# A change to a kernel

A Trainium2 kernel in raw Bass. Each change is traced through the code before it is run; then its result is given, and at the end why.

## The inputs

From the reference program:

~~~python
D_MODEL = 1024
BATCH = 1
SEQ = 2048
DEPTH = 1
DEC_BATCH = 8
DEC_SEQ = 1
PAST_LEN = 2048
PAGE_SIZE = 128
HEAD_DIM_A = 64
N_HEADS_A = D_MODEL // 128
N_KV_A = N_HEADS_A // 4
GROUP_A = N_HEADS_A // N_KV_A
WIDTH_A = N_HEADS_A * HEAD_DIM_A
WINDOW = 128
BLOCK_Q = 128
ROT_DIM = HEAD_DIM_A // 4
ROPE_THETA = 500000.0
HEAD_DIM_B = 128
N_HEADS_B = D_MODEL // 256
WIDTH_B = N_HEADS_B * HEAD_DIM_B
CHUNK_B = 64
EPS = 1e-6
PROJ_SIZES = [WIDTH_A, N_KV_A * HEAD_DIM_A, N_KV_A * HEAD_DIM_A, WIDTH_A,
              WIDTH_B, WIDTH_B, WIDTH_B, WIDTH_B]
D_IN = sum(PROJ_SIZES)
SPLIT_POINTS = [int(s) for s in np.cumsum(PROJ_SIZES)[:-1]]
kernel_name = 'hybrid_swa_sink_hgrn2_gated_merge_adaln_step'
_drawn_inputs = setup_inputs
def setup_inputs(seed: int = 0) -> dict:
    key = jax.random.key(seed)
    ks = jax.random.split(key, 24)
    f32 = jnp.float32
    nrm = lambda k, shape, s: jax.random.normal(k, shape, f32) * s
    D = D_MODEL
    return {
        'x_prompt': nrm(ks[0], (BATCH, SEQ, D), 1.0),
        'x_sample': nrm(ks[1], (DEC_BATCH, DEC_SEQ, D), 1.0),
        'cache_win_k': nrm(ks[2], (DEPTH, DEC_BATCH, WINDOW, N_KV_A, HEAD_DIM_A), 1.0),
        'cache_win_v': nrm(ks[3], (DEPTH, DEC_BATCH, WINDOW, N_KV_A, HEAD_DIM_A), 1.0),
        'state_hgrn': nrm(ks[4], (DEPTH, DEC_BATCH, N_HEADS_B, HEAD_DIM_B, HEAD_DIM_B), 0.3),
        'c_prompt': nrm(ks[5], (BATCH, D), 1.0),
        'c_sample': nrm(ks[6], (DEC_BATCH, D), 1.0),
        'w_ada': nrm(ks[7], (DEPTH, D, 3 * D), 0.5 * D ** -0.5),
        'b_ada': nrm(ks[8], (DEPTH, 3 * D), 0.02),
        'norm_g': 1.0 + nrm(ks[9], (DEPTH, D), 0.05),
        'w_in': nrm(ks[10], (DEPTH, D, D_IN), D ** -0.5),
        'q_norm_g': 1.0 + nrm(ks[11], (DEPTH, HEAD_DIM_A), 0.05),
        'k_norm_g': 1.0 + nrm(ks[12], (DEPTH, HEAD_DIM_A), 0.05),
        'sinks': nrm(ks[13], (DEPTH, N_HEADS_A), 0.5),
        'lb_logits': nrm(ks[14], (DEPTH + 1, WIDTH_B), 0.5),
        'o_norm_g': 1.0 + nrm(ks[15], (DEPTH, HEAD_DIM_B), 0.05),
        'w_merge': nrm(ks[16], (DEPTH, D, 2 * D), D ** -0.5),
        'b_merge': nrm(ks[17], (DEPTH, 2 * D), 0.1),
        'w_proj_a': nrm(ks[18], (DEPTH, WIDTH_A, D), WIDTH_A ** -0.5),
        'w_proj_b': nrm(ks[19], (DEPTH, WIDTH_B, D), WIDTH_B ** -0.5),
        'w_out': nrm(ks[20], (DEPTH, D, D), D ** -0.5),
    }
def setup_inputs(seed=0):
    import zlib
    import numpy as np
    out = dict(_drawn_inputs(seed))
    spreads = {}
    factors = {'q_norm_g': 27.185, 'sinks': 200.0, 'o_norm_g': 5.297, 'b_merge': 6.126}
    for name, (base, spread) in spreads.items():
        noise = np.random.default_rng([zlib.crc32(name.encode()), seed]).standard_normal(out[name].shape)
        drawn = base * np.exp(spread * noise) if base else spread * noise
        out[name] = __import__('jax').numpy.asarray(drawn.astype(out[name].dtype))
    for name, factor in factors.items():
        out[name] = (out[name] * factor).astype(out[name].dtype)
    return out
~~~

## The kernel

This version passes the check below. Parts that the changes do not touch are left out, as marked.

~~~python
import numpy as np
import concourse.bass as bass
from concourse import mybir
from contextlib import ExitStack
F32, F32R, I32, U8 = mybir.dt.float32, mybir.dt.float32r, mybir.dt.int32, mybir.dt.uint8
ALU, ACT, AX = mybir.AluOpType, mybir.ActivationFunctionType, mybir.AxisListType
D, SEQ, NS = 1024, 2048, 8
TB, NIT = 512, 4
P, KT, NT = 128, D // 128, TB // 128
HB = 4
DH, G, M4 = 64, 2, 4
EPS = 1e-6
NEG = -1e30
C_QA, C_KA, C_VA, C_ZA, C_QB, C_FB, C_IB, C_ZB = 0, 512, 640, 768, 1280, 1792, 2304, 2816
V_ADA, V_NG, V_BM, V_LB0, V_LB1, V_OG, NV = 0, 24, 32, 48, 52, 56, 57
def _merges():
    out = [(c, j) for j in range(4) for c in ("ga", "gb")]
# ... lines 18 to 31 stand in the diff
NB = len(BLOCKS)
BIX = {u: n for n, u in enumerate(BLOCKS)}
NSLOT, NRAW = 6, 3
SLOT = [n % NSLOT for n in range(22)] + [4, 5, 0, 1]
SLOT[18:22] = [0, 1, 2, 3]
SLOT += [(3 + n) % NSLOT for n in range(24)] + [3, 4, 5, 0, 1, 2, 3, 4]
def unit_blocks(u):
    kind, j = UNITS[u]
    if kind == "A":
        return [BIX[("q", m)] for m in range(3)]
    if kind == "B":
        return [BIX[("q", 3)], BIX[("k", 0)], BIX[("v", 0)]]
    if kind == "ib":
        return [BIX[("ib", h)] for h in range(4)]
    if kind in OUT_COLS:
        c, n = OUT_COLS[kind]
        return [BIX[("out", c + i)] for i in range(n)]
    return [BIX[("pa" if kind == "pb" else kind, j)]]
FIRST_UNIT, FINAL_UNIT = {}, {}
for _u in range(NU):
# ... lines 52 to 73 stand in the diff
    SPOT.append(_spot)
    HOLDER.append(_holder.get(SLOT[_b], -1))
    ATTACH.setdefault(_spot, []).append(_n)
    _holder[SLOT[_b]] = _it * NU + FINAL_UNIT[_b]
    if (_n, _b) in [(_n, b) for g in GROUPS.get(_it, []) for b in g]:
        _prev = max(_prev + .5, _spot + 1, NU + 29.5 if _it else 0)
        if _n in EARLY:
            _prev = EARLY[_n]
        if kind == "out":
            _prev = NU + OUT_AT[j]
        BURST_AT[_n] = _prev
        assert kind in ("q", "k", "v", "out") or _prev < _it * NU + FIRST_UNIT[_b] + (1 if _n in EARLY else 0), (_n, _prev)
SIDE, USES, BANK, PARTS = {}, {b: [] for b in ("XA", "XB", "XC", "XD")}, {}, {}
def put(it, u, hf, task, a, bank=None, key=None):
    SIDE.setdefault((it, u, hf), []).append((task, a, bank, key or (it, task, a)))
for _t in range(NT):
# ... lines 90 to 104 stand in the diff
                _s = BURST_AT[it * NB + _b] - it * NU
                put(it, int(_s), int(2 * _s) % 2, "bu", _b, "XD", (it, "sg", _n))
# ... lines 107 to 116 stand in the diff
        if _n < 8:
            at_half(it, S_AT[_n], "S", _n, "XA")
        if _n >= 1:
            at_half(it, S_AT[_n] + 1, "PV", _n - 1, "XB")
        if _n < 8:
# ... lines 122 to 135 stand in the diff
        put(it, 50, 1, "rstd", 0)
        for _t in range(NT):
            put(it, (55, 56, 60, 62)[_t], 1, "sx_", _t)
            put(it, (57, 59, 62, 64)[_t], 1, "xT", _t, "XB" if _t % 2 else "XA")
            put(it, (58, 60, 63, 65)[_t], 0, "hh", _t)
    if it == 0:
        for _n in range(11):
            _s = SAMPLE_SLOT[(0, _n)] + 1
            put(0, int(_s), int(2 * _s) % 2, "sy" if _n in (0, 1, 5) else "sx", _n, "XC")
        put(0, 9, 0, "sQ", 0, "XC")
        for _r in range(2):
            _u = (43, 52)[_r]
            put(0, _u, 0, "sT", _r, "XC"), put(0, _u + 1, 1, "sS", _r, "XC"), put(0, _u + 3, 0, "snorm", _r)
            put(0, _u + 4, 1, "sP", _r, "XC"), put(0, _u + 6, 0, "sO", _r, "XC")
    if it == 1:
        for _b in range(NS):
            put(1, _b, 0, "vB", _b, "XD")
            put(1, _b + 1, 0, "so", _b, "XC", (1, "so", 0))
        put(1, 9, 0, "soss", 0, "XC")
        for _n in range(6):
# ... lines 156 to 160 left out
for it in range(NIT):
# ... lines 162 to 188 left out
class Eng:
# ... lines 190 to 192 left out
    def wait_ge(self, name, n):
        if n > self.seen.get(name, 0):
            self.e.wait_ge(self.sems[name], n)
            self.seen[name] = n
    def done(self, ins, name=None, at=None, by=1):
        name = name or self.own
        self.n[name] = self.n.get(name, 0) + by
        ins.then_inc(self.sems[name], by)
        self.at = (name, at or self.n[name])
    def settle(self):
        self.wait_ge(*self.at)
    def unit_full(self, it, u):
        self.wait_ge(f"D{u % 2}_full", (it * NU + u) // 2 + 1)
    def unit_left(self, it, kind, j):
        u = UIX[(kind, j)]
        self.wait_ge(f"D{u % 2}_free", (it * NU + u) // 2 + 1)
    def leave(self, ins, it, u):
        self.done(ins, f"D{u % 2}_free", (it * NU + u) // 2 + 1)
    def full(self, *key):
        self.wait_ge(f"{BANK[key]}_full", USE[key] + 1)
    def freed(self, *key):
        self.wait_ge(f"{BANK[key]}_free", USE[key] + 1)
    def free(self, ins, *key):
        self.done(ins, f"{BANK[key]}_free", USE[key] + 1)
def build(nc, A, O):
    ctx = ExitStack()
    with ctx:
# ... lines 220 to 224 left out
        rope = sb("rope", [P, SEQ // P + 1, 24])
        misc = sb("misc", [P, 11])
        sel, gm = misc[:, 0:9], misc[:, 9:11]
        gain4 = sb("gain4", [P, 4, DH])
# ... lines 229 to 236 left out
        idle = sb("idle", [P, 1])
# ... lines 238 to 240 left out
        kbuf = sb("kbuf", [P, NT, 2 * DH])
# ... lines 242 to 247 left out
        grow = R1[:, 0:D]
# ... lines 249 to 256 left out
        qa, q3 = (yf[:, :, c:c + w].rearrange("p s (n d) -> p s n d", d=DH) for c, w in ((0, 384), (384, 128)))
        acc = sb("acc_t", [P, TB])
# ... lines 259 to 261 left out
        qkS, vS, ibS = rowsS[:, 0:640], rowsS[:, 640:768], rowsS[:, 768:1280]
# ... lines 263 to 266 left out
        sq_in = ibS[:, 0:256]
# ... lines 268 to 288 left out
        y_hi, y_lo = sb("y_hi_t", [P, KT, TB], F32R), sb("y_lo_t", [P, KT, TB], F32R)
# ... lines 290 to 296 left out
            a = sm[:, start[0]:start[0] + n]
            start[0] += n
            return a
        mx, negm, esk, rsum, rden = (small(4) for _ in range(5))
# ... lines 301 to 307 stand in the diff
        sS = sb("smS", [P, 704])
        def part(n, start=[0]):
            a = sS[:, start[0]:start[0] + n]
# ... lines 311 to 315 left out
        qz = qz_o.rearrange("p (b g m) -> p b g m", b=NS, g=G)
        oT = qz_o.rearrange("p (k b) -> p k b", b=NS)
        oww = pTs.rearrange("p (h b) -> p h b", b=NS)
        sq8, sqa, sqb, sqc = (part(10)[0:8] for _ in range(4))
        tS = part(64).rearrange("p (h b) -> p h b", b=NS)
        pb = {}
        for b, w in (("D0", 512), ("D1", 512), ("XA", 1024), ("XB", 1024), ("XC", 512), ("XD", 512)):
            pb[b] = ctx.enter_context(nc.psum_tensor(f"ps_{b}", [P, w], F32))
        XA, XB, XC, XD = (pb[b] for b in ("XA", "XB", "XC", "XD"))
        S = {n: ctx.enter_context(nc.semaphore("s_" + n)) for n in SEMS}
        def flat(t, n):
# ... lines 327 to 333 stand in the diff
        xs_row = R3[0:8, :]
        bg = R1[:, D:2 * D]
        lm_in = acc[:, 0:80]
        w_in, w_merge = A["w_in"][0], A["w_merge"][0]
        w_pa, w_pb, w_out = A["w_proj_a"][0], A["w_proj_b"][0], A["w_out"][0]
        x, xs = A["x_prompt"][0], A["x_sample"][:, 0, :]
        def block_dmas(n):
            kind, j = BLOCKS[n % NB]
            dst = w_raw[:, n % NRAW]
            if kind in ("q", "za"):
                c = (C_QA if kind == "q" else C_ZA) + DH * j
                return [(dst[:, :, DH * g:DH * g + DH],
                         w_in[:, c + 256 * g:c + 256 * g + DH].rearrange("(k p) c -> p k c", p=P))
                        for g in range(G)]
            if kind == "pa":
                cs = slice(P * j, P * j + P)
                return [(dst[DH * g:DH * g + DH, 0:4, :],
                         w_pa[256 * g:256 * g + 256, cs].rearrange("(m p) c -> p m c", p=DH))
# ... lines 352 to 362 left out
        for it in (0, 1):
# ... lines 364 to 369 left out
        def _(sp):
# ... lines 371 to 392 left out
            def weights(n):
                if n >= NRAW:
                    s.wait_ge("w_lo", n - NRAW + 1)
                    if n - NRAW in bursts:
                        s.wait_ge(*bursts[n - NRAW])
# ... lines 398 to 421 left out
            def event(what, it, a):
# ... lines 423 to 458 left out
                elif what == "sst":
                    s.unit_full(0, 59)
                    for b in range(NS):
                        load(s_st[:, b].rearrange("p (h v) -> p h v", h=HB),
                             A["state_hgrn"][0, b].rearrange("h k v -> k h v"), f"s_st{b}")
# ... lines 464 to 474 left out
            for n in range(NRAW):
                weights(n)
            load(ones[:, :], A["c_ones"], "p_load2")
            load(eye32[:, :], A["c_eye32"], "p_load2")
            load(lm_in, A["c_lmask"], "p_load2")
            load(rope[:, :, :], A["c_rope"].rearrange("p (t n) -> p t n", n=24), "p_load3")
# ... lines 481 to 487 stand in the diff
            load(sink_b[:, :], A["sinks"].broadcast_to([P, 8]), "p_load4")
            load(sink_s[:, :], A["sinks"].rearrange("a h -> h a"), "p_load4", allow_slow_non_contiguous=True)
            s.full(-1, "xT", 1)
            load(bg, A["b_ada"][:, 2 * D:3 * D].broadcast_to([P, D]), "p_bg")
            for n in range(NRAW, NIT * NB):
                while events and events[0][0] <= max(SPOT[n - NRAW], BURST_AT.get(n - NRAW, 0)):
# ... lines 494 to 497 left out
            s.wait_ge("k_sc", NIT)
            s.freed(NIT - 1, "st", 3)
            for n, src in ((2, kbuf[:, 3, :]), (3, vtok[:, NT, :])):
                load(O[n][0, 0].rearrange("p g d -> p (g d)"), src, "fin")
            load(O[4][0, 0].rearrange("h k v -> k h v"), state[:, :, :], "fin")
            for t in range(NT):
                s.wait_ge(f"out{t}", 16 * NIT)
# ... lines 505 to 508 left out
        def _(pe):
            mm, tr = nc.tensor.matmul, nc.tensor.transpose
# ... lines 511 to 516 left out
            for p in range(4):
                for k in (2 * p, 2 * p + 1):
                    s.wait_ge(f"ada{k}", 16)
# ... lines 520 to 523 left out
                s.done(ins, "p_mod")
                if p == 0:
                    s.wait_ge("p_load1", 16 * 6)
                    s.done(tr(XB[:, 512:512 + NV], vrow, ident[0:NV, 0:NV]), "p_T")
            s.wait_ge("p_vec", 1)
            def x_turn(it, t, src):
# ... lines 530 to 533 left out
                for k in range(KT):
# ... lines 535 to 537 left out
            s.wait_ge("p_rows", 4)
            s.wait_ge("p_xs", 1)
            for k in range(KT):
                tr(pb["D1"][:, NS * k:NS * k + NS], xs_row[:, P * k:P * k + P], ident[0:NS, 0:NS])
# ... lines 542 to 554 stand in the diff
                blocks = unit_blocks(u)
                bank = pb[f"D{u % 2}"]
                s0, nb = SLOT[blocks[0]], len(blocks)
                if hf_ == 0:
                    s.wait_ge(f"D{u % 2}_free", (it * NU + u) // 2)
                    s.wait_ge("w_lo", it * NB + blocks[-1] + 1)
                    if u < NT:
# ... lines 562 to 564 left out
                    if (kind, j) == ("pa", 0):
                        s.wait_ge("yl", 16 * it + 4)
                    if (kind, j) == ("pb", 0):
                        s.wait_ge("yl", 16 * it + 8)
                hi, lo, k0, nk = h_hi, h_lo, 0, KT
                if kind == "pa":
                    hi, lo, nk = ya_hi, ya_lo, 4
                elif kind == "pb":
                    hi, lo, k0, nk = yb_hi, yb_lo, 4, 4
                elif kind in OUT_COLS:
                    hi, lo = y_hi, y_lo
                for k in range(hf_ * nk // 2, (hf_ + 1) * nk // 2):
                    if u == 60:
                        s.wait_ge("yl", 16 * it + 9 + k)
                    for r, (w, a) in enumerate(((w_hi, hi), (w_hi, lo), (w_lo, hi))):
                        go, end = (k == 0 and r == 0), (k == nk - 1 and r == 2)
                        if kind in ("A", "B", "ib", *OUT_COLS):
                            ins = mm(bank[:, 0:P * nb].rearrange("p (n c) -> p n c", c=P), a[:, k, P * j:P * j + P],
                                     w[:, s0:s0 + nb, k, :], start=go, stop=end)
                        else:
                            ins = mm(bank[:, :], w[:, s0, k0 + k, :], a[:, k, :], start=go, stop=end)
                if hf_:
                    s.done(ins, f"D{u % 2}_full")
            def side(it, task, a, key):
# ... lines 589 to 593 left out
                    return
                if key not in USE:
                    return
                b = BANK[key]
# ... lines 598 to 604 stand in the diff
                                 start=True, stop=True)
                elif task == "gS":
                    for k in range(KT):
                        ins = mm(bank[:, NS * k:NS * k + NS], grow[:, P * k:P * k + P], sel[:, 0:NS],
# ... lines 609 to 615 stand in the diff
                    raw = w_raw[:, n % NRAW]
                    kind = BLOCKS[a][0]
                    if kind == "pa":
                        s.wait_ge("s_yb", 1)
                        s.freed(0, "sO", 1)
                        for h in range(2):
                            for k in range(4):
                                ins = mm(bank[32 * k:32 * k + 32, P * (2 * c + h):P * (2 * c + h) + P],
                                         yS[:, 4 * h + k, :], raw[:, 4 * h + k, :], start=True, stop=True)
                    else:
                        if kind == "out":
                            s.wait_ge("s_y", 4)
                        for k in range(KT):
                            ins = mm(bank[32 * (k % 4):32 * (k % 4) + 32, P * c:P * c + P], hS[:, k, :], raw[:, k, :],
                                     start=k < 4, stop=k >= 4)
                    if PARTS[key][-1] != (task, a):
# ... lines 632 to 680 left out
                elif task == "dg":
                    s.wait_ge("kk", 4 * it + 4)
                    s.unit_left(it, "qb", 3)
                    for n in range(16):
                        h, c = n // NT, P * (n % NT)
                        for g in range(4):
                            r = slice(c + 32 * g, c + 32 * g + 32)
                            ins = mm(bank[32 * g:32 * g + 32, 32 * n:32 * n + 32], kk[:, h, r], qq[:, h, r],
                                     start=True, stop=True)
                elif task == "level":
                    s.wait_ge("lvl", 8 * it + a + 1)
                    w = 2 ** a
                    for n in range(16):
                        h, c = n // NT, P * (n % NT)
                        for g in range(4) if a < 5 else (0, 2) if a == 5 else (0,):
                            r, left = slice(c + 32 * g, c + 32 * g + 32), 32
                            if a < 5:
                                right, m = qq[:, h, r].rearrange("p (n c r) -> p n c r", c=2, r=w)[:, :, 1, :], 16
                            else:
                                left = m = w
                                right = qq[:, h, c + 32 * g + w:c + 32 * g + 2 * w]
# ... lines 702 to 713 stand in the diff
                    for t in range(NT):
                        ins = tr(bank[:, P * t:P * t + P], kbuf[:, t, :], ident[:, :])
                elif task == "S":
                    t, mp = divmod(a, 2)
                    s.freed(it, "kt", 0)
                    for m in range(2):
                        for g in range(G):
                            r = slice(DH * g, DH * g + DH)
                            for i in range(0, P, 32):
                                c = 512 * g + 256 * m + i
                                ins = mm(bank[i:i + 32, c:c + 160], qT[r, 2 * mp + m, P * t + i:P * t + i + 32],
                                         kT[r, P * t + i:P * t + i + 160], start=True, stop=True)
                elif task == "PT":
                    s.wait_ge("p_norm", 8 * it + a + 1)
                    for kt in range(2):
                        for m in range(M4):
                            ins = tr(bank[:, 512 * kt + P * m:512 * kt + P * m + P], p_t[:, m, P * kt:P * kt + P],
# ... lines 731 to 768 left out
        def _(act):
            fn = nc.scalar.activation
            s = Eng(act, "act_step", S)
            def split_hi(n):
                s.wait_ge(f"w_in{n % NRAW}", came[n])
# ... lines 774 to 776 left out
            def squares(src, t, junk):
                for c in range(2):
                    s.wait_ge("xst", s.n.get("xst", 0))
# ... lines 780 to 784 left out
            def h_high(it, t):
# ... lines 786 to 788 left out
                s.done(fn(h_hi[:, :, P * t:P * t + P], hf[t % 2], ACT.Copy), "h_hi")
# ... lines 790 to 798 left out
            s.done(fn(lbt[:, 1:3, :], lbt[:, 1:3, :], ACT.Exp), "p_exp0")
            for t in range(NT):
                scale_x(-1, t, x_p[t])
            s.wait_ge("p_mod", 4)
            s.done(fn(mod_rows[:, 512:1024], pb["D1"][:, :], ACT.Copy), "p_rows")
            s.done(fn(mod_rows[:, 1536:2048], XD[:, :], ACT.Copy), "p_rows")
            for n in ATTACH[-1]:
# ... lines 806 to 814 stand in the diff
                kind, j = UNITS[u]
                bank = pb[f"D{u % 2}"]
                if kind in ("pa", "pb", *OUT_COLS):
                    return
                s.unit_full(it, u)
                if (kind, j) in TH:
                    dst = thx(kind, j)
                    if (it, kind, j) in TH_PREV:
                        it0, k0, j0 = TH_PREV[(it, kind, j)]
                        if k0 == "f":
                            s.wait_ge("kk", 4 * it0 + j0 + 1)
                        else:
                            s.unit_left(it0, {"ga": "pa", "gb": "pb"}.get(k0, k0), j0)
                    if kind == "za":
# ... lines 829 to 831 left out
                if kind == "f":
                    s.leave(fn(dst, bank[:, :], ACT.Tanh, scale=0.5), it, u)
                elif kind in ("ga", "gb"):
                    c = 8 * (kind == "gb") + j
                    s.leave(fn(dst, bank[:, :], ACT.Tanh, scale=0.5, bias=bm_half[:, c:c + 1]), it, u)
                elif kind in ("za", "zb"):
                    s.done(fn(dst, bank[:, :], ACT.Tanh, scale=0.5), "th_full")
                elif kind == "qb":
                    s.leave(fn(qq[:, j, :], bank[:, :], ACT.Copy), it, u)
                elif kind == "ib":
                    for t in range(NT):
# ... lines 843 to 849 stand in the diff
                    w = 384 if kind == "A" else 256
                    ins = fn(sqt[:, j % 2, 0:w], bank[:, 0:w], ACT.Square)
                    if kind == "B":
                        ins = fn(vtok[:, 1 + j, :], bank[:, 256:384], ACT.Copy)
                    s.done(ins, "sq")
            def high(dst, n):
                s.done(fn(dst, yf[:, n % 2, :] if dst.shape[-1] == TB else
                          yf[:, n % 2, :].rearrange("p (m n) -> p m n", m=4), ACT.Copy), "yh", n + 1)
# ... lines 858 to 864 stand in the diff
                        last = (it, g - 1) if g else (0, 10)
                        s.full(last[0], "sy" if last in ((0, 0), (0, 1), (0, 5)) else "sx", last[1])
                    n = P * len(PARTS[key]) * (2 if BLOCKS[a][0] == "pa" else 1)
                    s.free(fn(srow[:, 0:n], XD[:, 0:n], ACT.Copy), *key)
                elif task == "sx" and it == 0 and a != 4:
                    s.full(*key)
                    src = bank[:, 0:32].rearrange("p (h b) -> p h b", b=NS)
                    if a == 3:
                        s.free(fn(thS, src, ACT.Tanh, scale=0.5), *key)
                    elif a < 7:
                        s.done(fn(tS[:, 0:4] if a == 2 else tS[:, 4:8], src, ACT.Tanh, scale=0.5), "s_th")
                    else:
                        for c in range(4):
                            kind, j = BLOCKS[GROUPS[0][a][c]]
                            cb = 8 * (kind == "gb") + j
                            ins = fn(thg[:, 2 * j + (kind == "gb"), :], bank[:, NS * c:NS * c + NS], ACT.Tanh, scale=0.5,
                                     bias=bm_half[:, cb:cb + 1])
# ... lines 882 to 888 stand in the diff
                    fn(ps_s, ps_s, ACT.Exp)
                    s.done(fn(ses, ses, ACT.Exp), "s_exp")
                elif task == "qtA":
                    s.full(*key)
                    s.free(fn(qT[:, 0:3, P * a:P * a + P], bank[:, 0:384].rearrange("p (m n) -> p m n", m=3), ACT.Copy),
                           *key)
                elif task == "qtB":
                    s.full(*key)
                    s.free(fn(qT[:, 3, P * a:P * a + P], bank[:, 0:P], ACT.Copy), *key)
                elif task == "kt":
                    s.full(*key)
                    s.free(fn(kT[:, P:P + TB], bank[:, 0:TB], ACT.Copy), *key)
                elif task == "S":
                    s.wait_ge("smax", 8 * it + a + 1)
                    for m in range(M4):
                        fn(p_t[:, m, :], p_t[:, m, :], ACT.Exp, bias=negm[:, m:m + 1], accum_out=rsum[:, m:m + 1])
                    s.done(fn(esk, esk, ACT.Exp), "p_exp")
# ... lines 906 to 958 left out
        def _(dve):
            v = nc.vector
            tt, ts, stt, cp = v.tensor_tensor, v.tensor_scalar, v.scalar_tensor_tensor, v.tensor_copy
            s = Eng(dve, "dve_step", S)
            def do(ins, name=None):
                s.done(ins, name)
                s.settle()
# ... lines 966 to 968 left out
            def free(ins, *key):
                s.free(ins, *key)
                s.settle()
            def bear():
                v.memset(idle[:, :], 0.0)
            def rsqrt(out, a, t, u):
                do(ts(t.bitcast(I32), a.bitcast(I32), 1, None, ALU.logical_shift_right))
                do(ts(out.bitcast(I32), t.bitcast(I32), -1.0, float(0x5F3759DF), ALU.mult, ALU.add))
                for _ in range(3):
                    do(tt(t, out, out, ALU.mult))
                    do(tt(u, t, a, ALU.mult))
                    do(ts(t, u, -0.5, 1.5, ALU.mult, ALU.add))
                    do(tt(out, out, t, ALU.mult))
            def rotate(q, row, n):
                x16 = q[:, :, 0:16].rearrange("p n (c d) -> p n c d", c=2)
                np_ = q.shape[0]
                r1, r2 = rt1[0:np_, 0:n], rt2[0:np_, 0:n]
                row = row[0:np_]
                s.done(tt(r1, x16, row[:, 0:8].unsqueeze(1).unsqueeze(1).broadcast_to([np_, n, 2, 8]), ALU.mult))
                for c in range(2):
                    s.done(tt(r2[:, :, c, :], x16[:, :, 1 - c, :],
                              row[:, 8 + 8 * c:16 + 8 * c].unsqueeze(1).broadcast_to([np_, n, 8]), ALU.mult))
                s.settle()
                return tt(x16, r1, r2, ALU.add)
# ... lines 993 to 1044 left out
            s.wait_ge("p_mod", 4)
# ... lines 1046 to 1050 left out
            do(tt(gscale[:, :, :], mods[1], wide(V_ADA + KT, 9), ALU.add))
# ... lines 1052 to 1054 left out
            do(tt(hS[:, :, 0:NS], pb["D1"][:, 0:NS * KT].rearrange("p (k b) -> p k b", k=KT), gscale[:, :, 0:NS],
# ... lines 1056 to 1062 left out
            def evac(it, u):
                kind, j = UNITS[u]
                bank = pb[f"D{u % 2}"]
                if kind == "f":
                    s.unit_left(it, kind, j)
                    s.done(ts(ff[:, j, :], thx(kind, j), fs[:, j:j + 1], fb[:, j:j + 1], ALU.mult, ALU.add))
                    do(ts(kk[:, j, :], thx(kind, j), ks[:, j:j + 1], kb[:, j:j + 1], ALU.mult, ALU.add), "kk")
                elif kind == "A":
                    n = 8 * it + j
# ... lines 1072 to 1079 stand in the diff
                    s.done(v.tensor_reduce(rq_t[:, j, 0:6], sqt[:, j % 2, 0:384].rearrange("p (n d) -> p n d", d=DH),
                                           AX.X, ALU.add), "ssq")
                    do(rotate(q, rope[:, 4 * it + j, :], 6), "qa")
                elif kind == "B":
                    n = 8 * it + 4 + j
# ... lines 1085 to 1090 stand in the diff
                    src = bank[:, 0:256].rearrange("p (n d) -> p n d", d=DH)
                    s.done(tt(q, src[:, 0:2], gain4[:, 0:2, :], ALU.mult))
                    leave(tt(k, src[:, 2:4], gain4[:, 2:4, :], ALU.mult), it, u)
                    s.done(v.tensor_reduce(rq_t[:, j, 6:10], sqt[:, j % 2, 0:256].rearrange("p (n d) -> p n d", d=DH),
                                           AX.X, ALU.add), "ssq")
                    do(rotate(q, rope[:, 4 * it + j, :], 2), "qa")
                    do(rotate(k, rope[:, 4 * it + j, :], 2))
                elif kind in ("za", "zb"):
                    s.wait_ge("th_full", 8 * it + j + 4 * (kind == "zb") + 1)
                    if kind == "za":
                        for t in range(NT):
# ... lines 1102 to 1104 left out
                    leave(stt((sza if kind == "za" else szb)[:, j, :], thx(kind, j), 1.0, bank[:, :], ALU.add, ALU.mult),
# ... lines 1106 to 1110 left out
                elif kind == "pb":
# ... lines 1112 to 1114 left out
                    s.wait_ge("yl", n - 1)
# ... lines 1116 to 1126 left out
            def yf_slot(n):
                s.wait_ge("yl", n - 1)
                return yf[:, n % 2, :].rearrange("p (m n) -> p m n", m=4)
            def side(it, task, a, key):
# ... lines 1131 to 1149 left out
                elif task == "level":
# ... lines 1151 to 1160 left out
                    if a < 5:
                        bear()
                        free(v.copy_predicated(
                            AT32.rearrange("p n (b c r) -> p n b c r", c=2, r=w)[:, :, :, 1, :],
                            lmask[:, a, :].rearrange("p (b r) -> p b r", r=w).unsqueeze(1).broadcast_to([P, 16, 16 // w, w]),
                            bank[:, 0:256].rearrange("p (n b r) -> p n b r", n=16, r=w)), *key)
                    at = AT[:, :, :].rearrange("p h (t i) -> p (h t) i", t=NT)
                    if a == 4:
                        s.wait_ge("at0", it + 1)
                        for g in range(4):
                            r = slice(32 * g, 32 * g + 32)
                            s.done(cp(at[r, :, r], AT32[r]))
                        s.settle()
                    elif a == 5:
                        for g in (0, 2):
                            r, c = slice(32 * g, 32 * g + 32), 32 * g + 32
                            ins = cp(at[r, :, c:c + 32], bank[r, 0:512].rearrange("p (n i) -> p n i", i=32))
# ... lines 1178 to 1189 stand in the diff
                    if a == 0:
                        s.wait_ge("h_lo", 4 * it + 4)
                        s.wait_ge("p_load4", 48)
                    if a >= 1:
# ... lines 1194 to 1198 left out
                    for n in range(4):
                        g, m = n // 2, 2 * mp + n % 2
                        ins = v.tensor_tensor_reduce(
                            out=p_t[:, n, c:256], in0=XA[:, 256 * n + c:256 * n + 256], in1=amask[:, c:256],
                            scale=rq_t[:, t, 2 * m + g:2 * m + g + 1], scalar=sink_b[:, M4 * g + m:M4 * g + m + 1],
                            op0=ALU.add, op1=ALU.max, accum_out=mx[:, n:n + 1])
                    free(ins, *key)
                    s.done(ts(negm, mx, -1.0, None, ALU.mult))
                    sink4 = sink_b[:, :].rearrange("p (g q m) -> p g q m", g=G, q=2)[:, :, mp, :]
                    do(tt(esk.rearrange("p (g m) -> p g m", g=G), sink4, mx.rearrange("p (g m) -> p g m", g=G),
                          ALU.subtract), "smax")
                elif task == "norm":
                    s.wait_ge("p_exp", 8 * it + a + 1)
                    do(tt(rden, rsum, esk, ALU.add))
                    do(v.reciprocal(rden, rden))
                    do(tt(p_t, p_t, rden.unsqueeze(2).broadcast_to([P, M4, 256]), ALU.mult), "p_norm")
                elif task == "PV":
# ... lines 1216 to 1222 stand in the diff
                elif task == "st":
                    s.full(*key)
                    for h in range(HB):
                        ins = stt(state[:, h, :], state[:, h, :], ff[:, h, P * a:P * a + 1], bank[:, P * h:P * h + P],
                                  ALU.mult, ALU.add)
                    free(ins, *key)
                elif task == "onorm":
                    s.freed(it, "o", 3)
                    do(ts(oss, oss, 1.0 / P, EPS, ALU.mult, ALU.add))
                    rsqrt(orst, oss, ow1, ow2)
                    for t in range(NT):
                        o = kk[:, :, P * t:P * t + P]
                        s.done(tt(o, o, orst[:, HB * t:HB * t + HB].unsqueeze(2).broadcast_to([P, HB, P]), ALU.mult), "on")
                elif task == "yT":
                    s.full(*key)
                    free(stt(yf_slot(16 * it + 4 + a), bank[:, 0:512].rearrange("p (h n) -> p h n", h=HB), og_half[:, 0:1],
# ... lines 1239 to 1243 left out
                elif task == "sx" and it == 0 and a == 3:
                    s.freed(*key)
                    fw, kw = fs[:, :].unsqueeze(2).broadcast_to([P, HB, NS]), ks[:, :].unsqueeze(2).broadcast_to([P, HB, NS])
                    s.done(tt(fS, thS, fw, ALU.mult))
                    do(tt(kS, thS, kw, ALU.mult))
                    s.done(tt(fS, fS, fb[:, :].unsqueeze(2).broadcast_to([P, HB, NS]), ALU.add))
                    do(tt(kS, kS, kb[:, :].unsqueeze(2).broadcast_to([P, HB, NS]), ALU.add))
                elif task == "sx" and it == 0 and a == 4:
                    s.full(*key)
                    free(cp(qS, bank[:, 0:32].rearrange("p (h b) -> p h b", b=NS)), *key)
                elif task == "sx" and it == 0 and a in (2, 6):
                    s.wait_ge("s_th", 1 + (a == 6))
                    free(stt(zaS if a == 2 else zbS, tS[:, 0:4] if a == 2 else tS[:, 4:8], 1.0,
                             bank[:, 0:32].rearrange("p (h b) -> p h b", b=NS), ALU.add, ALU.mult), *key)
                elif task == "sy":
# ... lines 1259 to 1277 stand in the diff
                        q10 = qkS.rearrange("p (n d) -> p n d", d=DH)
                        do(tt(q10, q10, sq8.unsqueeze(2).broadcast_to([8, 10, DH]), ALU.mult), "s_rows")
                    else:
                        free(cp(ibS, bank[0:8, :]), *key)
                elif task == "sQ":
                    s.full(*key)
                    free(tt(qz, bank[:, 0:32].rearrange("p (m b) -> p b m", b=NS).unsqueeze(2).broadcast_to(
                        [P, NS, G, M4]), gm.unsqueeze(1).unsqueeze(3).broadcast_to([P, NS, G, M4]), ALU.mult), *key)
                elif task == "sT":
                    s.full(*key)
                    free(cp(kTs, bank[:, :].rearrange("p (b n) -> p b n", b=4)), *key)
                elif task == "sS":
                    s.full(*key)
                    sc = bank[0:8, :].rearrange("p (b n) -> p b n", b=4)
                    sink = sink_s[:, :].broadcast_to([8, 4])
                    do(v.tensor_reduce(smx, sc, AX.X, ALU.max))
                    do(tt(smx, smx, sink, ALU.max))
                    free(tt(ps_s, sc, smx.unsqueeze(2).broadcast_to([8, 4, P]), ALU.subtract), *key)
# ... lines 1296 to 1373 left out
                s.done(g_.tensor_tensor(dst, src, f32(hi), ALU.subtract), "yl", n + 1)
# ... lines 1375 to 1422 left out
    key = np.arange(2 * P)
# ... lines 1424 to 1451 left out
~~~

## The check

Each version is built for the chip and then run in the instruction-level simulator with its race detector on. The run must end, and the outputs must be finite and agree with the reference within bounds. A version can fail by a data race, a semaphore race, a deadlock, NaN or inf, wrong values, a read of memory that it has not written, or a refusal by the build. The simulator fills memory that was never written with NaN and refuses most reads of bytes that still belong to an earlier tile.

## Change 1, to the kernel above

~~~diff
--- before.py
+++ after.py
@@ -18,14 +18,14 @@
     for j in range(8):
         out += [("pa", j), ("pb", j)] + ([("ga", j + 2), ("gb", j + 2)] if 1 < j < 6 else [])
     return out
-UNITS = ([("A", t) for t in range(NT)] + [("B", t) for t in range(NT)] + [("za", m) for m in range(4)]
+UNITS = ([("B", t) for t in range(NT)] + [("A", t) for t in range(NT)] + [("za", m) for m in range(4)]
          + [("f", h) for h in range(4)] + [("qb", h) for h in range(4)] + [("ib", t) for t in range(NT)] + [("zb", h) for h in range(4)]
          + _merges()
          + [(o, t) for o in ("o0", "o1", "o2") for t in range(NT)])
 NU = len(UNITS)
 UIX = {u: n for n, u in enumerate(UNITS)}
 OUT_COLS = {"o0": (0, 3), "o1": (3, 3), "o2": (6, 2)}
-BLOCKS = ([("q", m) for m in range(4)] + [("k", 0), ("v", 0)] + [("za", m) for m in range(4)]
+BLOCKS = ([("q", 3), ("k", 0), ("v", 0)] + [("q", m) for m in range(3)] + [("za", m) for m in range(4)]
           + [("f", h) for h in range(4)] + [("qb", h) for h in range(4)] + [("ib", h) for h in range(4)]
           + [("zb", h) for h in range(4)] + [u for u in _merges() if u[0] != "pb"]
           + [("out", j) for j in range(8)])
@@ -52,22 +52,28 @@
     for _b in unit_blocks(_u):
         FIRST_UNIT.setdefault(_b, _u)
         FINAL_UNIT[_b] = _u
-GROUPS = {0: [["q0", "q1", "q2"], ["q3", "k0", "v0"], ["za0", "za1", "za2", "za3"], ["f0", "f1", "f2", "f3"],
+GROUPS = {0: [["q3", "k0", "v0"], ["q0", "q1", "q2"], ["za0", "za1", "za2", "za3"], ["f0", "f1", "f2", "f3"],
               ["qb0", "qb1", "qb2", "qb3"], ["ib0", "ib1", "ib2", "ib3"], ["zb0", "zb1", "zb2", "zb3"],
               ["ga0", "gb0", "ga1", "gb1"], ["ga2", "gb2", "ga3", "gb3"], ["ga4", "gb4", "ga5", "gb5"],
               ["ga6", "gb6", "ga7", "gb7"]],
           1: [["pa0", "pa1"], ["pa2", "pa3"], ["pa4", "pa5"], ["pa6", "pa7"],
               ["out0", "out1", "out2", "out3"], ["out4", "out5", "out6", "out7"]]}
 GROUPS = {it: [[BIX[(n[:-1], int(n[-1]))] for n in g] for g in gs] for it, gs in GROUPS.items()}
-EARLY = {BIX[n]: v for n, v in {("q", 0): .5, ("q", 1): .5, ("q", 2): 1, ("q", 3): 2, ("k", 0): 2.5,
-                                ("v", 0): 3}.items()}
+EARLY = {BIX[n]: v for n, v in {("q", 3): .5, ("k", 0): .5, ("v", 0): 1, ("q", 0): 2, ("q", 1): 2.5,
+                                ("q", 2): 3}.items()}
 OUT_AT = (60, 60.5, 61, 62, 62.5, 63.5, 65, 66)
 SPOT, HOLDER, ATTACH, BURST_AT = [], [], {}, {}
+IDEAL = [0] * (NIT * NB)
+for _n in reversed(range(NIT * NB)):
+    IDEAL[_n] = NU * (_n // NB) + FIRST_UNIT[_n % NB] - 2
+    if _n + 1 < NIT * NB:
+        IDEAL[_n] = min(IDEAL[_n], IDEAL[_n + 1] - .75)
 _holder, _prev = {}, -1
 for _n in range(NIT * NB):
     _it, _b = divmod(_n, NB)
     kind, j = BLOCKS[_b]
-    _spot = max([SPOT[-1] if SPOT else -1, _n - NRAW if _n < 8 else -1, _holder.get(SLOT[_b], -1)])
+    _spot = max([SPOT[-1] if SPOT else -1, _n - NRAW if _n < 8 else -1, _holder.get(SLOT[_b], -1),
+                 int(IDEAL[_n]) if _n >= 8 else -1])
     if _n - NRAW in BURST_AT and _n >= 8:
         _spot = max(_spot, int(BURST_AT[_n - NRAW] + .5))
     assert _spot < _it * NU + FIRST_UNIT[_b], (_n, _spot)
@@ -90,15 +96,16 @@
     BANK[(-1, "xT", _t)] = "XB" if _t % 2 else "XA"
     USES[BANK[(-1, "xT", _t)]].append((-1, "xT", _t))
 SAMPLE_SLOT = {}
-S_AT = (20, 22, 25, 27, 30, 32, 35, 37, 40)
+S_AT = (18, 20, 23, 26, 28, 31, 33, 36, 38)
 def at_half(it, n, *rest):
     put(it, n // 2, n % 2, *rest)
 put(0, 0, 0, "xturn", 3)
 for it in range(NIT):
     if it == 0:
-        put(0, 2, 1, "late", 0)
-        put(0, 4, 0, "gb", 0, "XB")
-        put(0, 4, 1, "gS", 0, "XC")
+        put(0, 3, 0, "gm", 0, "XA")
+        put(0, 4, 1, "late", 0)
+        put(0, 5, 1, "gb", 0, "XB")
+        put(0, 5, 1, "gS", 0, "XC")
     if it < 2:
         for _n, _g in enumerate(GROUPS[it]):
             for _b in _g:
@@ -107,10 +114,11 @@
             SAMPLE_SLOT[(it, _n)] = _s
     put(it, 8, 1, "at0", 0)
     for _t in range(NT):
-        put(it, 2 + _t, 0, "qtA", _t, "XB" if _t % 2 else "XA")
-        put(it, 6 + _t, 0, "qtB", _t, "XB" if _t % 2 else "XA")
+        put(it, 2 + _t, 0, "qtB", _t, "XB" if _t % 2 else "XA")
+        put(it, 6 + _t, 0, "qtA", _t, "XB" if _t % 2 else "XA")
+    put(it, 3, 1, "rsk", 0)
+    put(it, 5, 1, "kt", 0, "XA")
     put(it, 7, 1, "rsq", 0)
-    put(it, 9, 0, "kt", 0, "XA")
     for _n in range(9):
         if _n >= 1:
             at_half(it, S_AT[_n], "PT", _n - 1, "XB")
@@ -122,14 +130,14 @@
             at_half(it, S_AT[_n] + 1, "norm", _n)
     put(it, 20, 0, "dg", 0, "XA")
     for _l in range(7):
-        at_half(it, 42 + 2 * _l + (_l > 4), "level", _l, "XA" if _l % 2 else "XB")
+        at_half(it, 42 + 2 * _l, "level", _l, "XA" if _l % 2 else "XB")
     for _t in range(NT):
-        put(it, 28 + _t, 1, "KT", _t, "XC")
-        put(it, 29 + _t, 0, "o", _t, "XB")
-        put(it, 29 + _t, 0, "st", _t, "XA")
-    put(it, 32, 1, "onorm", 0)
+        put(it, 28 + _t, 0, "KT", _t, "XC")
+        put(it, 28 + _t, 1, "o", _t, "XB")
+        put(it, 28 + _t, 1, "st", _t, "XA")
+    put(it, 32, 0, "onorm", 0)
     for _t in range(NT):
-        put(it, 34 + _t // 2, _t % 2, "yT", _t, "XB" if _t % 2 else "XA")
+        at_half(it, 67 + _t, "yT", _t, "XB" if _t % 2 else "XA")
     if it < NIT - 1:
         for _n, _t in enumerate((2, 3, 0, 1)):
             put(it, (40, 41, 46, 47)[_n], 1, "xst", _t)
@@ -301,7 +309,7 @@
         oss, orst, ow1, ow2 = (small(16) for _ in range(4))
         rt1, rt2 = (small(96).rearrange("p (n c d) -> p n c d", c=2, d=8) for _ in range(2))
         rq, rqa, rqt, rqu = (small(40) for _ in range(4))
-        rq_t, rqa_t = (r.rearrange("p (t n) -> p t n", t=NT) for r in (rq, rqa))
+        rq_t, rqa_t, rqt_t, rqu_t = (r.rearrange("p (t n) -> p t n", t=NT) for r in (rq, rqa, rqt, rqu))
         xst, rst, xw1, xw2, xw3 = small(8), small(4), small(4), small(4), small(4)
         bst, mv, rs8, t8, u8 = small(12).rearrange("p (a b) -> p a b", a=2), small(2), small(1), small(1), small(1)
         smx, ses, ssum = small(4)[0:8], small(4)[0:8], small(4)[0:8]
@@ -327,7 +335,7 @@
             return t.rearrange("p h n -> p (h n)")[:, 0:n]
         ada = [flat(t, 2 * D) for t in (qq[:, :, :], ff[:, :, :], kk[:, :, :], qT[:, :, :], sza[:, :, :],
                                         ibtok[:, :, :], s_st[:, 0:4], th[:, :, :])]
-        gate_w = [t.rearrange("p (k n) -> p k n", k=2) for t in ada[3:7]]
+        gate_w = [ada[k].rearrange("p (k n) -> p k n", k=2) for k in (1, 2, 4, 5)]
         x_p = [x_t[:, 0], x_t[:, 1]] + [s_st[:, 4 + 2 * n:6 + 2 * n].rearrange("p a n -> p (a n)") for n in (0, 1)]
         mod_rows = ada[0]
         cT = yS
@@ -481,7 +489,7 @@
             for n in range(4):
                 load(gain4[:, n, :], A["q_norm_g" if n < 2 else "k_norm_g"].broadcast_to([P, DH]), "p_load3")
             for p in range(4):
-                s.wait_ge("p_mod", (2, 3, 3, 4)[p])
+                s.wait_ge("p_mod", (1, 2, 3, 3)[p])
                 load(gate_w[p], A["w_ada"][0, 2 * P * p:2 * P * p + 2 * P, 2 * D:3 * D].rearrange(
                     "(k p) n -> p k n", p=P), f"gw{p}")
             load(amask[:, :], A["c_amask"], "p_load4")
@@ -542,13 +550,6 @@
             for n in range(2 * KT):
                 ins = mm(pb["D0"][:, 9 * n:9 * n + 9], mod_rows[:, P * n:P * n + P], sel, start=True, stop=True)
             s.done(ins, "p_T")
-            for p in range(4):
-                s.wait_ge(f"gw{p}", 16)
-                for n, b in enumerate((XC, XD)):
-                    for k in (2 * p, 2 * p + 1):
-                        r = slice(32 * (k % 4), 32 * (k % 4) + 32)
-                        ins = mm(b[r, :], cT[:, k, :], gate_w[p][:, k % 2, 512 * n:512 * n + 512], start=k < 4, stop=k >= 4)
-            s.done(ins, "p_mod")
             x_turn(-1, 2, x_p[2])
             def dense(it, u, hf_):
                 kind, j = UNITS[u]
@@ -598,7 +599,16 @@
                 bank = pb[b]
                 if PARTS[key][0] == (task, a):
                     s.wait_ge(f"{b}_free", USE[key])
-                if task == "gb":
+                if task == "gm":
+                    for p in range(4):
+                        s.wait_ge(f"gw{p}", 16)
+                        for n in range(2):
+                            for k in (2 * p, 2 * p + 1):
+                                r = slice(32 * (k % 4), 32 * (k % 4) + 32)
+                                ins = mm(bank[r, 512 * n:512 * n + 512], cT[:, k, :],
+                                         gate_w[p][:, k % 2, 512 * n:512 * n + 512], start=k < 4, stop=k >= 4)
+                elif task == "gb":
+                    s.wait_ge("grow", 1)
                     s.wait_ge("p_late", 1)
                     for n in range(2):
                         ins = mm(bank[:, 512 * n:512 * n + 512], selbc, grow[:, 512 * n:512 * n + 512],
@@ -609,7 +619,6 @@
                                  start=True, stop=True)
                 elif task == "bu":
                     n = it * NB + a
-                    s.wait_ge("grow", 2)
                     s.wait_ge("p_scale", 1)
                     s.wait_ge(f"w_in{n % NRAW}", came[n])
                     c = [b_ for _, b_ in PARTS[key]].index(a)
@@ -702,12 +711,12 @@
                             ins = mm(bank[32 * g:32 * g + left, m * n:m * n + m], kk[:, h, c + 32 * g:c + 32 * g + left],
                                      right, start=True, stop=True)
                 elif task == "qtA":
-                    s.wait_ge("qa", 8 * it + a + 1)
+                    s.wait_ge("qa", 8 * it + 4 + a + 1)
                     for m in range(3):
                         ins = tr(bank[:, P * m:P * m + P], qa[:, a % 2, 2 * m:2 * m + 2].rearrange("p n d -> p (n d)"),
                                  ident[:, :])
                 elif task == "qtB":
-                    s.wait_ge("qa", 8 * it + 4 + a + 1)
+                    s.wait_ge("qa", 8 * it + a + 1)
                     ins = tr(bank[:, 0:P], q3[:, a % 2].rearrange("p n d -> p (n d)"), ident[:, :])
                 elif task == "kt":
                     s.wait_ge("k_sc", it + 1)
@@ -806,9 +815,6 @@
                 split_hi(n)
             h_high(-1, 0)
             h_high(-1, 1)
-            s.wait_ge("p_mod", 5)
-            s.done(fn(grow[:, 0:512], XC[:, :], ACT.Copy), "grow")
-            s.done(fn(grow[:, 512:1024], XD[:, :], ACT.Copy), "grow")
             h_high(-1, 2)
             h_high(-1, 3)
             def evac(it, u):
@@ -843,7 +849,7 @@
                         s.wait_ge(f"out{t}", 16 * it)
                     s.leave(fn(ibtok[:, j, :], bank[:, :], ACT.Copy), it, u)
                 elif kind in ("A", "B"):
-                    n = 8 * it + j + 4 * (kind == "B")
+                    n = 8 * it + j + 4 * (kind == "A")
                     if it and n % 8 == 0:
                         s.unit_left(it - 1, "pb", 7)
                     s.wait_ge("ssq", n - 1)
@@ -858,7 +864,12 @@
             def side(it, task, a, key):
                 if key in USE:
                     bank = pb[BANK[key]]
-                if task == "bu" and PARTS[key][-1] == (task, a):
+                if task == "gm":
+                    s.full(*key)
+                    s.done(fn(grow, bank[:, :], ACT.Copy), "grow")
+                    s.wait_ge("grow", 1)
+                    s.free(fn(idle[:, :], idle[:, :], ACT.Copy), *key)
+                elif task == "bu" and PARTS[key][-1] == (task, a):
                     g = key[2]
                     s.full(*key)
                     if g or it:
@@ -882,7 +893,7 @@
                         s.free(ins, *key)
                 elif task == "sy" and a in (0, 1):
                     s.full(*key)
-                    dst, w = (acc[0:8, 0:384], 384) if a == 0 else (sq_in, 256)
+                    dst, w = (sq_in, 256) if a == 0 else (acc[0:8, 0:384], 384)
                     s.done(fn(dst, bank[0:8, 0:w], ACT.Square), "s_sq8")
                 elif task == "sS":
                     s.wait_ge("s_sc", a + 1)
@@ -1072,8 +1083,6 @@
                     s.wait_ge("sq", n + 1)
                     if j >= 2:
                         s.full(it, "qtA", j - 2)
-                    elif j == 0:
-                        s.wait_ge("yl", 16 * it)
                     q = qa[:, j % 2]
                     leave(tt(q, bank[:, 0:384].rearrange("p (n d) -> p n d", d=DH),
                              gain4[:, 0:1, :].broadcast_to([P, 6, DH]), ALU.mult), it, u)
@@ -1085,6 +1094,8 @@
                     s.wait_ge("sq", n + 1)
                     if j >= 2:
                         s.full(it, "qtB", j - 2)
+                    elif j == 0:
+                        s.wait_ge("yl", 16 * it)
                     if it and j == 0:
                         s.full(it - 1, "kt", 0)
                     q, k = q3[:, j % 2], kbuf[:, j, :].rearrange("p (n d) -> p n d", d=DH)
@@ -1178,12 +1189,16 @@
                             s.done(ins) if not g else free(ins, *key)
                     elif a == 6:
                         free(cp(at[0:64, :, 64:128], bank[0:64, :].rearrange("p (n i) -> p n i", i=64)), *key)
-                elif task == "rsq":
-                    do(ts(rqa, rq, 1.0 / DH, EPS, ALU.mult, ALU.add))
-                    rsqrt(rq, rqa, rqt, rqu)
-                    s.done(ts(rq_t[:, :, 0:8], rq_t[:, :, 0:8], DH ** -0.5, None, ALU.mult))
-                    k4 = kbuf[:, :, :].rearrange("p t (g d) -> p t g d", g=G)
-                    do(tt(k4, k4, rq_t[:, :, 8:10].unsqueeze(3).broadcast_to([P, NT, G, DH]), ALU.mult), "k_sc")
+                elif task in ("rsk", "rsq"):
+                    r = slice(6, 10) if task == "rsk" else slice(0, 6)
+                    q, w, t1, t2 = (v_[:, :, r] for v_ in (rq_t, rqa_t, rqt_t, rqu_t))
+                    do(ts(w, q, 1.0 / DH, EPS, ALU.mult, ALU.add))
+                    rsqrt(q, w, t1, t2)
+                    r = slice(6, 8) if task == "rsk" else r
+                    s.done(ts(rq_t[:, :, r], rq_t[:, :, r], DH ** -0.5, None, ALU.mult))
+                    if task == "rsk":
+                        k4 = kbuf[:, :, :].rearrange("p t (g d) -> p t g d", g=G)
+                        do(tt(k4, k4, rq_t[:, :, 8:10].unsqueeze(3).broadcast_to([P, NT, G, DH]), ALU.mult), "k_sc")
                 elif task == "S":
                     t, mp = divmod(a, 2)
                     c = P if (it, t) == (0, 0) else 0
@@ -1216,7 +1231,7 @@
                     t, mp = divmod(a, 2)
                     pair = slice(2 * mp, 2 * mp + 2)
                     if a == 0:
-                        s.full(it, "qtB", 3)
+                        s.full(it, "qtA", 3)
                     s.full(*key)
                     free(stt(yf_slot(16 * it + t)[:, pair], XB[:, 0:256].rearrange("p (m n) -> p m n", m=2), 0.5,
                              sza[:, pair, P * t:P * t + P], ALU.mult, ALU.mult), *key)
@@ -1259,19 +1274,19 @@
                     s.full(*key)
                     if a == 0:
                         s.wait_ge("s_sq8", 1)
-                        free(tt(qkS[:, 0:384].rearrange("p (n d) -> p n d", d=DH),
-                                bank[0:8, 0:384].rearrange("p (n d) -> p n d", d=DH),
-                                gain4[0:8, 0:1, :].broadcast_to([8, 6, DH]), ALU.mult), *key)
-                        do(v.tensor_reduce(sq8[:, 0:6], acc[0:8, 0:384].rearrange("p (n d) -> p n d", d=DH), AX.X, ALU.add))
-                        do(rotate(qkS[:, 0:384].rearrange("p (n d) -> p n d", d=DH), rope[:, 16, :], 6))
-                    elif a == 1:
-                        s.wait_ge("s_sq8", 2)
                         s.done(cp(vS, bank[0:8, 256:384]))
                         free(tt(qkS[:, 384:640].rearrange("p (n d) -> p n d", d=DH),
                                 bank[0:8, 0:256].rearrange("p (n d) -> p n d", d=DH), gain4[0:8], ALU.mult), *key)
                         do(v.tensor_reduce(sq8[:, 6:10], sq_in.rearrange("p (n d) -> p n d", d=DH),
                                            AX.X, ALU.add))
                         do(rotate(qkS[:, 384:640].rearrange("p (n d) -> p n d", d=DH), rope[:, 16, :], 4))
+                    elif a == 1:
+                        s.wait_ge("s_sq8", 2)
+                        free(tt(qkS[:, 0:384].rearrange("p (n d) -> p n d", d=DH),
+                                bank[0:8, 0:384].rearrange("p (n d) -> p n d", d=DH),
+                                gain4[0:8, 0:1, :].broadcast_to([8, 6, DH]), ALU.mult), *key)
+                        do(v.tensor_reduce(sq8[:, 0:6], acc[0:8, 0:384].rearrange("p (n d) -> p n d", d=DH), AX.X, ALU.add))
+                        do(rotate(qkS[:, 0:384].rearrange("p (n d) -> p n d", d=DH), rope[:, 16, :], 6))
                         do(ts(sqa, sq8, 1.0 / DH, EPS, ALU.mult, ALU.add))
                         rsqrt(sq8, sqa, sqb, sqc)
                         do(ts(sq8[:, 0:8], sq8[:, 0:8], DH ** -0.5, None, ALU.mult))
~~~

### Trace

1. The hunks in diff order.
- `UNITS`, `BLOCKS`: the four B units (q3, k, v) become units 0 to 3 and A becomes 4 to 7; weight blocks are reordered to match.
- `GROUPS`, `EARLY`, `IDEAL`: sample groups 0 and 1 are swapped; weight spots get a lower bound.
- Schedule: new `gm` in XA at (3,0) and `rsk` at (3,1); `late`, `gb`, `gS`, `kt`, `qtA`, `qtB`, `S_AT`, levels, `KT`, `o`, `st`, `onorm`, `yT` move.
- `rqt_t`, `rqu_t`: views of scratch. `gate_w`: now ada 1, 2, 4, 5, with `p_mod` waits 1, 2, 3, 3.
- PE: the gate matmuls leave the prologue for `gm`; `gb` waits `grow` 1; `bu` loses `grow` 2; the `qa` counts of `qtA` and `qtB` are swapped.
- ScalarE: the prologue gate copies go; `evac` gets `n = 8 * it + j + 4 * (kind == "A")`; `gm` copies XA to `grow`; `sy` is swapped.
- VectorE: the `yl` wait moves to B; `rsq` is split; `PV` waits `qtA` 3; `sy` is swapped.

2. Weight slots. q3, k0, v0 are blocks 0 to 2 in slots 0 to 2, and q0 to q2 are blocks 3 to 5 in slots 3 to 5. `w[:, s0:s0 + nb, k, :]` takes a contiguous run for B (s0 = 0) and for A (s0 = 3). It fits.

3. Does `IDEAL` break an assert in iteration 0? For ib3, `IDEAL` is 20 - 2 = 18, ib0 gets 15.75, qb3 gets 15, f0 gets 9.75 and za2 gets 8. Middle trip: za2 (n = 8) has spot 8 and burst 9, below its first unit 10. ib3 has spot 18 and burst 19, below 20. The assert `_prev < _it * NU + FIRST_UNIT[_b]` holds in these trips.

4. Gate weights. `gate_w[0]` is ada[1], read by the p = 0 pass of the prologue loop, so `p_mod` 1 suffices. ada[2] is read at p = 1 (`p_mod` 2), and ada[4] and ada[5] at p = 2 (`p_mod` 3). The list `(1, 2, 3, 3)[p]` matches. Moving off qT is needed, since `qtB` now writes `qT[:, 3]` at unit 2. Those four buffers (ff, kk, sza, ibtok) next get unit results from units 8 onward, after `gm` in PE program order.

5. `gm` matmuls. Each quadrant `r` of both XA banks gets `start=k < 4` first, then an accumulating pass for k + 4, so no second start clears a half-built sum. XA holds 1024 fp32, two banks, and each matmul writes 512 in one. The ScalarE copy reads both banks in one instruction; the Trainium skill's advanced-details page allows reading several banks at once. `gS` follows `gb`, and `gb` waits `grow` 1.

6. `bu` without its `grow` wait: does XD still hold undrained prologue data? XD goes to `mod_rows[:, 1536:2048]` under `p_rows`, and PE passes `s.wait_ge("p_rows", 4)` before the units. No gate matmul uses XD any more, so the removed wait guarded nothing left.

7. `s.free(fn(idle[:, :], idle[:, :], ACT.Copy), *key)` reads `idle`. The printed writer is `bear()`, first seen in `level`, near unit 21. Whether a left-out line fills `idle` before unit 3 is not shown, so this remains possible only.

8. Square handshake between ScalarE and VectorE. ScalarE after the change: `n = 8 * it + j + 4 * (kind == "A")`, then `s.wait_ge("ssq", n - 1)`, the squares, and `s.done(ins, "sq")`. For unit 0 (B, j = 0) n = 0; unit 1, n = 1; unit 2, n = 2; unit 4 (A, j = 0), n = 4. This counts in the new unit order.

VectorE: the hunk at old line 1072 begins with `s.wait_ge("sq", n + 1)`. The line before it, `n = 8 * it + j` under `elif kind == "A":`, stands outside the hunk. For B, `n = 8 * it + 4 + j` stands just before the hunk at old line 1085. Neither is altered. Are these values in agreement with the new order?

9. First trips in iteration 0, with `sq` and `ssq` at 0.
- PE fills D0 for unit 0 and D1 for unit 1.
- ScalarE unit 0: waits `ssq` -1, passes, `sq` = 1. Unit 1: waits `ssq` 0, passes, `sq` = 2.
- VectorE unit 0 is B with j = 0, so n = 4 and it waits `sq` >= 5.
- `ssq` is raised in the A and B branches by the `tensor_reduce`, which comes after that `sq` wait. It stays 0.
- ScalarE unit 2: n = 2, waits `ssq` >= 1. It stops here, so `sq` stays at 2.
- PE unit 2 waits `D0_free` >= (0 + 2) // 2 = 1. That increment is the `leave` of unit 0 in VectorE's B branch, after its blocked wait.

Could another instruction raise `sq`? The only printed increment is `s.done(ins, "sq")` in ScalarE's A/B branch; the sample squares use `s_sq8`. Nothing printed breaks the cycle: VectorE needs `sq` 5, ScalarE needs `ssq` 1, PE needs `D0_free` 1.

10. Comparison with the old order: A was unit 0 with n = 0 on both engines, and B unit 4 with n = 4 on both. Only ScalarE's numbering was swapped. The swapped `qa` waits on PE agree with the new order, as B units raise `qa` first, so VectorE's two `n` lines are the odd ones out. For A they would wait only `sq` 1 to 4, too little, but A is never reached.

11. Remaining places. `rsk` scales columns 6 to 9 and `rsq` columns 0 to 5, and both multiply the q columns by `DH ** -0.5`; `S` indexes 2m + g, 0 to 7, so all are covered. `S` waits only for `kt`, now earlier than `qtA`. At (9,0) its XA reuse waits `XA_free` past `qtA` 2, which covers t = 0 and 2. `qtA` 3 waits `XB_free` past `qtA` 1, covering t = 1. `PT` at half 20 waits past `qtA` 3, covering t = 3. `qtB` precedes all of these in the same banks, so each qT read is ordered.

12. `sy`: group 0 supplies q3, k, v, with squares of 256 columns in `sq_in`; group 1 supplies q0 to q2 in `acc`. The `s_sq8` counts 1 and 2 agree, and normalisation follows the second. This closes.

13. Weighing. The uncertain `idle` read at (3,0) lies behind PE's unit 2, which never starts, so it cannot be met first. The square-count cycle of step 9 occurs in the first units on every schedule, before any output is written. The forecast is a deadlock: VectorE waits for `sq` 5 while ScalarE, stopped at `sq` 2, waits for `ssq` 1.

Verdict before the run: it deadlocks (chance of passing: 3 in 100).

### Result

The version deadlocked.

~~~text
DeadlockException: Deadlock detected!
simulate(): machine quiescent with 22 timeline(s) still parked — deadlock:
  core 0 I-1047: parked on SemWait { wait: SyncWait { sync_type: semaphore, id: 102, ant_name: Some("s_D0_free"), wait_mode: sem_ge_imm, wait_value: Some(1), wait_reg: None }, receive_overhead_ns: 12 }
  core 0 I-112: parked on SemWait { wait: SyncWait { sync_type: semaphore, id: 117, ant_name: Some("s_burst"), wait_mode: sem_ge_imm, wait_value: Some(3), wait_reg: None }, receive_overhead_ns: 0 }
  core 0 I-11961: parked on SemWait { wait: SyncWait { sync_type: semaphore, id: 104, ant_name: Some("s_XA_full"), wait_mode: sem_ge_imm, wait_value: Some(3), wait_reg: None }, receive_overhead_ns: 8 }
  core 0 I-13900: parked on SemWait { wait: SyncWait { sync_type: semaphore, id: 120, ant_name: Some("s_sq"), wait_mode: sem_ge_imm, wait_value: Some(5), wait_reg: None }, receive_overhead_ns: 7 }
[cut]
~~~

## Trying a fix

Step 9 found it. `s_sq` at 5 is VectorE's wait for unit 0, and `s_D0_free` at 1 is PE's for unit 2. `s_XA_full` at 3 is likely ScalarE at `qtB` 0. The message is cut. Both VectorE `n` lines need the swap.

~~~diff
--- before.py
+++ after.py
@@ -1080,5 +1080,5 @@
                     do(ts(kk[:, j, :], thx(kind, j), ks[:, j:j + 1], kb[:, j:j + 1], ALU.mult, ALU.add), "kk")
                 elif kind == "A":
-                    n = 8 * it + j
+                    n = 8 * it + 4 + j
                     s.wait_ge("sq", n + 1)
                     if j >= 2:
@@ -1091,5 +1091,5 @@
                     do(rotate(q, rope[:, 4 * it + j, :], 6), "qa")
                 elif kind == "B":
-                    n = 8 * it + 4 + j
+                    n = 8 * it + j
                     s.wait_ge("sq", n + 1)
                     if j >= 2:
~~~

VectorE now waits for `sq` 1 to 4 in the B units and 5 to 8 in the A units, which is ScalarE's numbering, so `ssq`, `D0_free` and `qa` can rise. The first fault hid everything from unit 2 on. The main risk is the ScalarE copy of `idle` in `gm`, whose first writer is not printed; bank order and slot timing weigh less. A pass is more likely than not. Chance of passing: 66 in 100.

The patched version passed the check.

The pass confirms that the two VectorE `n` lines were the fault; the patched version was not run on a chip. The patch cures it: the waits follow the real unit order, with no order added and no part of the change given up. The code shows no other place to mend. Reading `XA_full` 3 as ScalarE's rested on left-out lines, and the run does not settle it. No run tested either hunk alone.

## Why change 1 failed

Both engines must number the A and B units in execution order, since each waits on a counter that the other raises unit by unit. The rule comes from the code's `sq` and `ssq` handshake. Before the change A came first in `UNITS` and in the numbering of both engines. A chip would hang too, since these are ordinary semaphore waits with no other printed increment.

The trace in hindsight. The forecast was right, by the right cause. Steps 8 and 9 decided it.

Not borne out: step 9's "It stops here" at `ssq` 1, repeated in step 13 as "ScalarE, stopped at `sq` 2, waits for `ssq` 1". In ScalarE's `evac` the line `s.unit_full(it, u)` comes before the `ssq` wait. For unit 2 it needs `D0_full` 2, which PE cannot raise while it is parked on `D0_free` 1. ScalarE therefore stops before the `ssq` wait, likely still earlier, in its `qtB` 0 copy; the order of side tasks and units rests on left-out lines. The deadlock holds either way.

Step 7's doubt about `idle` is settled for the simulator: the patched version leaves that line alone and passes.

To carry over. When units are reordered, recompute the handshake index on both engines that share a counter: here `n` in ScalarE's and in VectorE's A and B branches, including index lines that the diff leaves untouched.
